# A change to a kernel

A Trainium2 kernel in Tile for eight cores. Each change is traced through the code before it is run; then its result is given, and at the end why.

## The reference

~~~python
import math
import jax, jax.numpy as jnp
from jax import lax
import numpy as np
D_MODEL = 1024
BATCH = 1
SEQ = 512
DEPTH = 2
N_META = 16
N_A = DEPTH // 2
N_B = DEPTH - N_A
N_HEADS = 8
HEAD_DIM = D_MODEL // N_HEADS
D_FF = 2816
CONV_WIDTH = 3
BLOCK = 128
PAD = (-N_META) % BLOCK
LN_EPS = 1e-5
DEEPNORM_ALPHA = (2 * DEPTH) ** 0.25
DEEPNORM_BETA = (8 * DEPTH) ** -0.25
NEG_INF = -1e30
kernel_name = "yoco_shortconv_fox_macaron_deepnorm"
def layer_norm(x, g, b):
    xf = x.astype(jnp.float32)
    mu = jnp.mean(xf, axis=-1, keepdims=True)
    var = jnp.mean(jnp.square(xf - mu), axis=-1, keepdims=True)
    y = (xf - mu) * lax.rsqrt(var + LN_EPS) * g.astype(jnp.float32) + b.astype(jnp.float32)
    return y.astype(x.dtype)
def swiglu(x, wg, wu, wd):
    return (jax.nn.silu(x @ wg) * (x @ wu)) @ wd
def short_conv(x, w_in, w_conv, w_out):
    bgate, cgate, val = jnp.split(x @ w_in, 3, axis=-1)
    u = cgate * val
    y = lax.conv_general_dilated(
        u, w_conv[:, None, :].astype(u.dtype),
        window_strides=(1,), padding=[(CONV_WIDTH - 1, 0)],
        dimension_numbers=("NWC", "WIO", "NWC"),
        feature_group_count=D_MODEL)
    return (bgate * y) @ w_out
def shared_kv(h, kv_w, f_bias):
    bsz, L, _ = h.shape
    kvf = h @ kv_w
    k = kvf[..., :D_MODEL].reshape(bsz, L, N_HEADS, HEAD_DIM)
    v = kvf[..., D_MODEL:2 * D_MODEL].reshape(bsz, L, N_HEADS, HEAD_DIM)
    f_logit = (kvf[..., 2 * D_MODEL:] + f_bias).astype(jnp.float32)
    log_f = jax.nn.log_sigmoid(f_logit)
    pad4 = ((0, 0), (PAD, 0), (0, 0), (0, 0))
    k = jnp.pad(k, pad4).transpose(0, 2, 1, 3)
    v = jnp.pad(v, pad4).transpose(0, 2, 1, 3)
    log_f = jnp.pad(log_f, ((0, 0), (PAD, 0), (0, 0)))
    c = jnp.cumsum(log_f, axis=1).transpose(0, 2, 1)
    return k, v, c
def forgetting_attention(h, w_q, w_o, k, v, c):
    bsz, L, _ = h.shape
    Lp = L + PAD
    n_blocks = Lp // BLOCK
    scale = 1.0 / math.sqrt(HEAD_DIM)
    q = (h @ w_q).reshape(bsz, L, N_HEADS, HEAD_DIM)
    q = jnp.pad(q, ((0, 0), (PAD, 0), (0, 0), (0, 0))).transpose(0, 2, 1, 3)
    k_pos = jnp.arange(Lp)
    def one_block(i):
        start = i * BLOCK
        qb = lax.dynamic_slice_in_dim(q, start, BLOCK, axis=2)
        cq = lax.dynamic_slice_in_dim(c, start, BLOCK, axis=2)
        s = jnp.einsum("bhqd,bhkd->bhqk", qb, k).astype(jnp.float32) * scale
        s = s + cq[..., :, None] - c[..., None, :]
        q_pos = start + jnp.arange(BLOCK)
        mask = (k_pos[None, :] <= q_pos[:, None]) & (k_pos[None, :] >= PAD)
        s = jnp.where(mask, s, NEG_INF)
        p = jax.nn.softmax(s, axis=-1)
        return jnp.einsum("bhqk,bhkd->bhqd", p.astype(v.dtype), v)
    o = lax.map(one_block, jnp.arange(n_blocks))
    o = o.transpose(1, 0, 3, 2, 4).reshape(bsz, Lp, D_MODEL)[:, PAD:]
    return o @ w_o
def setup_float32(seed: int = 0) -> dict:
    key = jax.random.key(0)
    ks = jax.random.split(key, 20)
    f32 = jnp.float32
    def nrm(k, shape, scale):
        return jax.random.normal(k, shape, f32) * scale
    d_s = D_MODEL ** -0.5
    f_s = D_FF ** -0.5
    x = nrm(ks[0], (BATCH, SEQ, D_MODEL), 1.0)
    meta = nrm(ks[1], (N_META, D_MODEL), 1.0)
    ffn1_wg = nrm(ks[2], (DEPTH, D_MODEL, D_FF), d_s)
    ffn1_wu = nrm(ks[3], (DEPTH, D_MODEL, D_FF), d_s)
    ffn1_wd = nrm(ks[4], (DEPTH, D_FF, D_MODEL), f_s * DEEPNORM_BETA)
    ffn2_wg = nrm(ks[5], (DEPTH, D_MODEL, D_FF), d_s)
    ffn2_wu = nrm(ks[6], (DEPTH, D_MODEL, D_FF), d_s)
    ffn2_wd = nrm(ks[7], (DEPTH, D_FF, D_MODEL), f_s * DEEPNORM_BETA)
    ln_gain = 1.0 + nrm(ks[8], (DEPTH, 3, D_MODEL), 0.02)
    ln_bias = nrm(ks[9], (DEPTH, 3, D_MODEL), 0.02)
    conv_w_in = nrm(ks[10], (N_A, D_MODEL, 3 * D_MODEL), d_s)
    conv_w = nrm(ks[11], (N_A, CONV_WIDTH, D_MODEL), CONV_WIDTH ** -0.5)
    conv_w_out = nrm(ks[12], (N_A, D_MODEL, D_MODEL), d_s * DEEPNORM_BETA)
    w_k = nrm(ks[13], (D_MODEL, D_MODEL), d_s)
    w_v = nrm(ks[14], (D_MODEL, D_MODEL), d_s * DEEPNORM_BETA)
    w_f = nrm(ks[15], (D_MODEL, N_HEADS), d_s * 0.5)
    kv_w = jnp.concatenate([w_k, w_v, w_f], axis=1)
    f_bias = 3.0 + nrm(ks[16], (N_HEADS,), 0.5)
    attn_w_q = nrm(ks[17], (N_B, D_MODEL, D_MODEL), d_s)
    attn_w_o = nrm(ks[18], (N_B, D_MODEL, D_MODEL), d_s * DEEPNORM_BETA)
    return {"x": x, "meta": meta,
            "ffn1_wg": ffn1_wg, "ffn1_wu": ffn1_wu, "ffn1_wd": ffn1_wd,
            "ffn2_wg": ffn2_wg, "ffn2_wu": ffn2_wu, "ffn2_wd": ffn2_wd,
            "ln_gain": ln_gain, "ln_bias": ln_bias,
            "conv_w_in": conv_w_in, "conv_w": conv_w, "conv_w_out": conv_w_out,
            "kv_w": kv_w, "f_bias": f_bias,
            "attn_w_q": attn_w_q, "attn_w_o": attn_w_o}
def reference_float32(x, meta, ffn1_wg, ffn1_wu, ffn1_wd, ffn2_wg, ffn2_wu, ffn2_wd,
              ln_gain, ln_bias, conv_w_in, conv_w, conv_w_out, kv_w, f_bias,
              attn_w_q, attn_w_o):
    bsz = x.shape[0]
    h = jnp.concatenate(
        [jnp.broadcast_to(meta.astype(x.dtype)[None], (bsz, N_META, D_MODEL)), x], axis=1)
    k_sh = v_sh = c_sh = None
    for l in range(DEPTH):
        h = layer_norm(DEEPNORM_ALPHA * h + 0.5 * swiglu(h, ffn1_wg[l], ffn1_wu[l], ffn1_wd[l]),
                       ln_gain[l, 0], ln_bias[l, 0])
        if l < N_A:
            mix = short_conv(h, conv_w_in[l], conv_w[l], conv_w_out[l])
        else:
            j = l - N_A
            mix = forgetting_attention(h, attn_w_q[j], attn_w_o[j], k_sh, v_sh, c_sh)
        h = layer_norm(DEEPNORM_ALPHA * h + mix, ln_gain[l, 1], ln_bias[l, 1])
        h = layer_norm(DEEPNORM_ALPHA * h + 0.5 * swiglu(h, ffn2_wg[l], ffn2_wu[l], ffn2_wd[l]),
                       ln_gain[l, 2], ln_bias[l, 2])
        if l == N_A - 1:
            k_sh, v_sh, c_sh = shared_kv(h, kv_w, f_bias)
    return h[:, N_META:]
_drawn_inputs = setup_float32
def setup_float32(seed=0):
    import zlib
    import numpy as np
    out = dict(_drawn_inputs(seed))
    spreads = {}
    factors = {'meta': 10.935, 'f_bias': 26.624, 'attn_w_q': 2.986}
    for name, (base, spread) in spreads.items():
        noise = np.random.default_rng([zlib.crc32(name.encode()), seed]).standard_normal(out[name].shape)
        drawn = base * np.exp(spread * noise) if base else spread * noise
        out[name] = __import__('jax').numpy.asarray(drawn.astype(out[name].dtype))
    for name, factor in factors.items():
        out[name] = (out[name] * factor).astype(out[name].dtype)
    return out
def setup_inputs():
    return {k: jnp.asarray(v).astype(jnp.bfloat16) for k, v in setup_float32(0).items()}
def reference(**inputs):
    out = reference_float32(**{k: v.astype(jnp.float32) for k, v in inputs.items()})
    return jax.tree.map(lambda v: v.astype(jnp.bfloat16), out)
~~~

## The kernel

This version passes the check below. Parts that the changes do not touch are left out, as marked.

~~~python
from concourse import mybir
import concourse.bass as bass
from concourse.masks import make_identity, make_causal_mask
CORES = ("core_a", "core_b", "hbm")
def input_shard_spec():
    return {
        "ffn1_wg": (None, None, CORES),
        "ffn1_wu": (None, None, CORES),
        "ffn1_wd": (None, CORES, None),
        "ffn2_wg": (None, None, CORES),
        "ffn2_wu": (None, None, CORES),
        "ffn2_wd": (None, CORES, None),
        "conv_w": (None, None, CORES),
        "conv_w_out": (None, CORES, None),
        "attn_w_q": (None, None, CORES),
        "attn_w_o": (None, CORES, None),
        "f_bias": (CORES,),
    }
GROUPS = [list(range(8))]
ALPHA = 4.0 ** 0.25
EPS = 1e-5
FT = ((0, 128), (128, 128), (256, 96))
SEED = -1.8343391965361263e-20
C3, CA, CB, CC = -0.31380043, 2.525840348338506, -1.675495131029699, 2.764005295886142
DG = ((0, 3), (3, 6), (6, 8))
NCH = 4
T0 = (0, 144, 272, 400)
NS = (144, 128, 128, 128)
NT0 = (18, 16, 16, 16, 8)
LAST = ((0, 0, 16), (1, 0, 16), (2, 0, 16), (3, 0, 8), (3, 8, 8))
KT = [(0, 16), (16, 144), (144, 272), (272, 400), (400, 528)]
BANKS = {"mm": 4, "ln": 1, "tr": 2, "wm": 1}
LOAD_START = 15.0
LOAD_DUTY = 0.42
WARM = 0.8
LNMM = False
NSEMS = 12
KSPLIT = (0,)
def PS(li, c):
    return int(li < 5 or c < 3)
def SW(li, c):
    return c > 0 if li < 3 else li == 3 or c < 3
def DSPLIT(li, c):
    return False
def RS(li, c):
    return False
def PR(li, c):
    return -ORDER[li, c]
ORDER = {(li, c): li * 4 + c for li in (0, 1, 2, 2.6, 3, 4, 5) for c in range(5)}
ORDER.update({(6 + li, c): li * 4 + c for li in range(6) for c in range(5)})
class Plan:
    COLL = (0.65, 0.35)
    def __init__(self):
        self.ops = []
        self.last_w = {}
        self.readers = {}
        self.cur = 0
    def bank(self, kind):
        return {"kind": kind, "ops": [], "tile": None}
    def op(self, eng, dur, fn, r=(), w=(), b=(), prio=None, table=None, release=0.0, kind=None):
        i = len(self.ops)
        deps = set()
        for k in r:
            deps |= self.last_w.get(k, set())
            self.readers.setdefault(k, set()).add(i)
        for k in w:
            deps |= self.last_w.get(k, set()) | self.readers.get(k, set())
            self.last_w[k] = {i}
            self.readers[k] = set()
        deps.discard(i)
        for x in b:
            x["ops"].append(i)
        engs = (eng,) if isinstance(eng, str) else eng
        self.ops.append(dict(i=i, engs=engs, dur=dur, fn=fn, deps=deps, b=b, prio=self.cur if prio is None else prio, table=table, release=release, kind=kind, w=list(w)))
        return i
# ... lines 76 to 110 left out
        def alloc_at(o):
            t = 0.0
            for x in o["b"]:
                if "slot" not in x:
                    f = [s for s in slots[x["kind"]] if s is not None]
                    if not f:
                        return None
                    t = max(t, min(f))
            return t
# ... lines 120 to 163 left out
        return sorted(range(n), key=lambda i: (start[i], i))
def kernel(tc, ins, outs):
# ... lines 166 to 169 left out
    A = mybir.ActivationFunctionType
    Op = mybir.AluOpType
    X = mybir.AxisListType.X
    V = nc.vector
    S = nc.scalar
    G = nc.gpsimd
# ... lines 176 to 178 left out
        def matmul(self, *a, **k):
            self.last = nc.tensor.matmul(*a, **k)
        def transpose(self, *a, **k):
            self.last = nc.tensor.transpose(*a, **k)
    T = PE()
    SYNC = mybir.DependencyInfo(mybir.DependencyClass.Sync, mybir.DependencyReason.DATA)
    RSQ = (
# ... lines 186 to 191 left out
    P = Plan()
    op = P.op
    def mmt(n, cols):
        return n * max(0.027, cols * 0.000514)
    def ev(cols, rate=0.96):
        return {"ACT": 0.06 + cols / 1200, "DVE": 0.065 + cols / rate / 1000}
    def vt_(cols, rate=0.96):
        return 0.065 + cols / rate / 1000
    with (
        tc.tile_pool(name="w", bufs=1) as wp,
        tc.tile_pool(name="act", bufs=1) as ap,
        tc.tile_pool(name="ps", bufs=1, space=bass.MemoryType.PSUM) as pp,
    ):
        made = {}
        def at(shape, dt, name):
            if name not in made:
                made[name] = ap.tile(shape, dt, name=name)
            return made[name]
        banks = {k: [pp.tile([128, 8, 128], bf, name=f"tr{i}") if k == "tr" else pp.tile([128, 512], f32, name=f"{k}{i}") for i in range(c)]
                 for k, c in BANKS.items()}
        def B(x):
            return banks[x["kind"]][x["slot"]]
        pid = nc.sync.partition_id()
        pidg = nc.gpsimd.partition_id()
        def evac(dst, src, eng):
            if eng == "ACT":
                S.copy(dst, src)
            else:
                V.tensor_copy(dst, src)
        EV = ("ACT", "DVE")
        load_clock = [0.0]
        def load(key, us, dst, src, late=True):
            rel = 1.2
            if late:
                rel = LOAD_START + load_clock[0] / LOAD_DUTY
                load_clock[0] += us
            i = op("DMA", us, lambda e: nc.sync.dma_start(out=dst(), in_=src()), w=[key], kind="load", release=rel)
            P.ops[i]["prio"] = -100 - i / 1000
            P.ops[i]["late"] = late
        xs = wp.tile([128, 4, 1024], bf, name="xs")
        xm = wp.tile([16, 1024], bf, name="xm")
        lnp_raw = wp.tile([48, 2, 128], bf, name="lnp_raw")
        cw_raw = wp.tile([128, 3], bf, name="cw_raw")
        fb_raw = wp.tile([128, 1], bf, name="fb_raw")
        W = {}
        def load_w(name, l, cols, late=True, key=None):
            t = wp.tile([128, 8, cols], bf, name=f"{name}_{l}")
            src = lambda: ins[name][l].rearrange("(k p) f -> p k f", p=128)
            n = (4 if late else 2) if cols > 128 else 1
            for a in range(n):
                ks = slice(a * 8 // n, (a + 1) * 8 // n)
                load((name, l, a), cols * 8 / 1310 / n, lambda ks=ks: t[:, ks], lambda ks=ks: src()[:, ks], late)
            return t, [(name, l, a) for a in range(n)]
        def load_wd(name, l, late=True):
            t = wp.tile([128, 3, 1024], bf, name=f"{name}_{l}")
            if not late:
                load((name, l, 0), 1.58, lambda: t[:, 0:2], lambda: ins[name][l, 0:256].rearrange("(k p) d -> p k d", p=128), late)
                load((name, l, 1), 0.6, lambda: t[0:96, 2], lambda: ins[name][l, 256:352], late)
                return t, [(name, l, 0), (name, l, 1)]
            for k, (f0, fn) in enumerate(FT):
                load((name, l, k), 0.6 if k == 2 else 0.79, lambda k=k, fn=fn: t[0:fn, k], lambda f0=f0, fn=fn: ins[name][l, f0:f0 + fn])
            return t, [(name, l, k) for k in range(3)]
        def load_cols(name, src, offs, tot):
            t = wp.tile([128, 8, tot], bf, name=name)
            b = 0
            for i, (o, n) in enumerate(offs):
                load((name, i), 1.46 if n > 1 else 0.45, lambda b=b, n=n: t[:, :, b:b + n],
                     lambda o=o, n=n: src.rearrange("(k p) c -> p k c", p=128)[:, :, bass.ds(pid * n + o, n)])
                b += n
            return t, [(name, i) for i in range(len(offs))]
        def load_row(name):
            t = wp.tile([128, 1024], bf, name="r_" + name)
            load((name, 0), 0.8, lambda: t[:], lambda: ins[name][0])
            return t, [(name, 0)]
        def xload(c):
            load(("xs", c), 0.78, lambda: xs[:, c], lambda: ins["x"][0, c * 128:(c + 1) * 128], False)
        load(("xm",), 0.09, lambda: xm[:], lambda: ins["meta"][:, :], False)
        xload(0)
        W["g", 0, 1] = load_w("ffn1_wg", 0, 352, False)
        xload(1)
        W["u", 0, 1] = load_w("ffn1_wu", 0, 352, False)
        load(("lnp0",), 0.07, lambda: lnp_raw[:, 0], lambda: ins["ln_gain"][:, :, :].rearrange("l s (k p) -> (l s k) p", p=128), False)
        load(("lnp1",), 0.07, lambda: lnp_raw[:, 1], lambda: ins["ln_bias"][:, :, :].rearrange("l s (k p) -> (l s k) p", p=128), False)
        xload(2)
        W["d", 0, 1] = load_wd("ffn1_wd", 0, False)
        xload(3)
        load(("cw_raw",), 0.17, lambda: cw_raw[:], lambda: ins["conv_w"][0].rearrange("j c -> c j"), False)
        load(("fb_raw",), 0.06, lambda: fb_raw[:], lambda: ins["f_bias"][None, :].to_broadcast([128, 1]), False)
        wcin, wcin_k = load_cols("wcin", ins["conv_w_in"][0], ((1024, 128), (2048, 128), (0, 128)), 384)
        wcout, wcout_k = load_row("conv_w_out")
        for s in ("g", "u"):
            W[s, 0, 2] = load_w("ffn2_w" + s, 0, 352)
        W["d", 0, 2] = load_wd("ffn2_wd", 0)
        wkv, wkv_k = load_cols("wkv", ins["kv_w"], ((0, 128), (1024, 128), (2048, 1)), 257)
        for s in ("g", "u"):
            W[s, 1, 1] = load_w("ffn1_w" + s, 1, 352)
# ... lines 288 to 293 left out
        ident = wp.tile([128, 128], bf, name="ident")
        make_identity(nc, ident[:])
        onesd = wp.tile([128, 128], bf, name="onesd")
        V.memset(onesd[:], 1.0 / 1024)
        gexp = wp.tile([128, 2, 48, 18], bf, name="gexp")
        cdiag = wp.tile([128, 3, 128], bf, name="cdiag")
        cmask = wp.tile([128, 128], bf, name="cmask")
        utri = wp.tile([128, 128], f32, name="utri")
        onesf = wp.tile([128, 128], f32, name="onesf")
        ones3 = wp.tile([3, 128], bf, name="ones3")
        fg = wp.tile([128, 6, 5], f32, name="fg")
        pre = wp.tile([128, 6], f32, name="pre")
        fc = wp.tile([128, 5, 3], bf, name="fc")
        fb = wp.tile([128, 1], f32, name="fb")
        ubuf = wp.tile([128, 2 + 528], bf, name="ubuf")
        lng = wp.tile([128, 2, 48], bf, name="lng")
        cw = wp.tile([128, 3], f32, name="cw")
        s5 = wp.tile([1, 1], bf, name="s5")
        kT = wp.tile([128, 528], bf, name="kT")
        vt = wp.tile([128, 5, 128], bf, name="vt")
        ct = wp.tile([3, 528], bf, name="ct")
        op("ACT", 0.06, lambda e: S.activation(s5[0:1, 0:1], ident[0:1, 0:1], A.Silu), w=["s5"], table=("silu",))
        wb = P.bank("mm")
        for _ in range(14):
            op("PE", 0.215, lambda e: [T.matmul(B(wb)[:, 0:128], lhsT=onesd[:], rhs=onesd[:], start=True, stop=True) for _ in range(2)], b=[wb], release=0.8, prio=-200)
        def setup():
            x = P.bank("tr")
            def tr(e):
                for j in range(2):
                    T.transpose(B(x)[:, j, 0:48], lnp_raw[:, j], ident[0:48, 0:48])
            op("PE", 0.15, tr, r=[("lnp0",), ("lnp1",)], w=["lngp"], b=[x])
            op("DVE", 0.2, lambda e: V.tensor_copy(lng[:], B(x)[:, 0:2, 0:48]), r=["lngp"], w=["lng"], b=[x])
            for li in range(6):
# ... lines 327 to 332 left out
                    def cd(e):
                        G.memset(ubuf[:, 0:2], 0.0)
                        for j in range(3):
                            G.tensor_scalar(out=cdiag[:, j], in0=ident[:], scalar1=cw[:, j:j + 1], scalar2=None, op0=Op.mult)
                    op("POOL", 1.0, cd, r=["cw"], w=["cdiag"])
            def rest(e):
                make_causal_mask(nc, cmask[:], -1e30)
                G.memset(onesf[:], 1.0)
                G.memset(utri[:], 1.0)
                G.affine_select(out=utri[:], in_=utri[:], compare_op=Op.is_ge, fill=0.0, base=0, pattern=[[1, 128]], channel_multiplier=-1)
                G.memset(ones3[:], 1.0)
                G.memset(fg[:, 0], 1e30)
                G.memset(pre[:, 0:1], 0.0)
                G.tensor_copy(fb[:], fb_raw[:])
            op("POOL", 4.0, rest, r=[("fb_raw",)], w=["consts"])
        def transpose_in(c, dst, parts):
            for src, key, lo, n in parts:
                for a in (0, 4):
                    x = P.bank("tr")
                    def tr(e, src=src, n=n, x=x, a=a):
                        for k in range(4):
                            T.transpose(B(x)[:, k, 0:n], src[:, (a + k) * 128:(a + k + 1) * 128], ident[0:n, 0:n])
                    op("PE", 0.27 if n > 16 else 0.11, tr, r=[key], w=[("trx", c, a, lo)], b=[x])
                    op(EV, ev(4 * n, 1.6), lambda e, a=a, lo=lo, n=n, x=x: evac(dst[:, a:a + 4, lo:lo + n], B(x)[:, 0:4, 0:n], e),
                       r=[("trx", c, a, lo)], w=[("h", c, a, lo)], b=[x])
        class Rows:
            def __init__(self, tile, flat, keys, lo=0):
                self.tile, self.flat, self.lo, self.keys = tile, flat, lo, keys
            def rhs(self, k):
                return self.tile[:, k, self.lo:] if self.flat else self.tile[:, :, k, :]
        def mm8(x, lo, n, lhs, h, rows=128, ks=range(8), first=True):
            def f(e):
                for k in ks:
                    T.matmul(B(x)[0:rows, lo:lo + n], lhsT=lhs(k), rhs=h.rhs(k), start=(k == 0 and first), stop=(k == 7), skip_group_check=len(ks) < 8)
            return f
        def down(c, li, wfn, wk, rhs, rk, ks, N, nt):
            part = at([128, 64 * NT0[c]], bf, f"part{c}")[:, 0:64 * nt].rearrange("p (s k t) -> p s k t", s=8, k=8)
            for gi, (d0, d1) in enumerate(DG):
                x = P.bank("mm")
                def mm(e, d0=d0, d1=d1, x=x, ks=ks, first=True):
                    for d in range(d0, d1):
                        for i, (k, kn) in enumerate(ks):
                            T.matmul(B(x)[:, (d - d0) * N:(d - d0 + 1) * N], lhsT=wfn(k, kn, d), rhs=rhs[0:kn, k], start=(first and d == d0 and i == 0), stop=(k == last), skip_group_check=True)
                m = d1 - d0
                last = ks[-1][0]
                if len(ks) == 3 and DSPLIT(li, c):
                    op("PE", mmt(m * 2, N), lambda e, mm=mm: mm(e, ks=ks[0:2]), r=wk + rk[0:1], w=[("dm", c, gi)], b=[x])
                    op("PE", mmt(m, N), lambda e, mm=mm: mm(e, ks=ks[2:3], first=False), r=wk + rk[1:2] + [("dm", c, gi)], w=[("dn", c, gi)], b=[x])
                else:
                    op("PE", mmt(m * len(ks), N), mm, r=wk + rk, w=[("dn", c, gi)], b=[x])
                op(EV, ev((d1 - d0) * N), lambda e, d0=d0, d1=d1, x=x: evac(
                    part[:, :, d0:d1].rearrange("p s d t -> p d s t"),
                    B(x)[:, 0:(d1 - d0) * N].rearrange("p (d s t) -> p d s t", s=8, t=nt), e),
                    r=[("dn", c, gi)], w=[("part", c, gi)], b=[x])
            return part
        def third(c, l, wg, wu, wk, h, act, x):
            f0, fn = FT[2]
            def mm(e):
                for k in range(8):
                    for j, w in enumerate((wg, wu)):
                        T.matmul(B(x)[:, j * fn:(j + 1) * fn], lhsT=h.rhs(k), rhs=w[:, k, f0:f0 + fn], start=(k == 0 and j == 0), stop=(k == 7), skip_group_check=True)
            op("PE", mmt(16, fn), mm, r=wk + h.keys, w=[("p2", c)], b=[x])
            sg = at([128, fn], bf, f"sgt{c}")
            at_ = at([128, fn], bf, f"actt{c}")
            gp, up = (lambda: B(x)[:, 0:fn]), (lambda: B(x)[:, fn:2 * fn])
            if l == 0:
                op("ACT", 0.06 + fn / 1200, lambda e: S.activation(sg[:], gp(), A.Silu), r=[("p2", c)], w=[("sgt", c)], b=[x], table=("silu",))
            else:
                th = at([128, fn], f32, f"tht{c % 2}")
                op("ACT", 0.06 + fn / 1200, lambda e: S.activation(th[:], gp(), A.Tanh, scale=0.5), r=[("p2", c)], w=[("tht", c % 2)], b=[x], table=("silu", "exp"))
                op("DVE", vt_(fn), lambda e: V.scalar_tensor_tensor(out=sg[:], in0=th[:], scalar=1.0, in1=gp(), op0=Op.add, op1=Op.mult),
                   r=[("p2", c), ("tht", c % 2)], w=[("sgt", c)], b=[x])
            op("DVE", vt_(fn), lambda e: V.scalar_tensor_tensor(out=at_[:], in0=sg[:], scalar=0.5 if l == 0 else 0.25, in1=up(), op0=Op.mult, op1=Op.mult),
               r=[("p2", c), ("sgt", c)], w=[("actt", c)], b=[x])
            t = P.bank("tr")
            op("PE", 0.066, lambda e: T.transpose(B(t)[0:fn, 0], at_[:], ident[:]), r=[("actt", c)], w=[("act2", c)], b=[t])
            op(EV, ev(128, 1.6), lambda e: evac(act[0:fn, 2], B(t)[0:fn, 0], e), r=[("act2", c)], w=[("act", c, 1)], b=[t])
        def ffn(c, li, l, s, h, N, nt):
            P.cur = PR(li, c)
# ... lines 412 to 414 left out
            th = at([128, 3, N], f32, f"th{c % 2}_{N}") if l == 1 else None
            xg, xu, x2 = P.bank("mm"), P.bank("mm"), P.bank("mm")
            place = {("g", 0): (xg, 0), ("g", 1): (xg, N), ("u", 0): (xu, 0), ("u", 1): (xu, N), ("g", 2): (x2, 0), ("u", 2): (x2, N)}
            swap = SW(li, c)
            for nm, i in (("g", 0), ("g", 1), ("u", 0), ("u", 1), ("g", 2), ("u", 2))[0:4 if swap else 6]:
                w, wk = (wg, wgk) if nm == "g" else (wu, wuk)
                f0, fn = FT[i]
                x, lo = place[nm, i]
                lhs = lambda k, w=w, f0=f0, fn=fn: w[:, k, f0:f0 + fn]
                if li or c not in KSPLIT:
                    op("PE", mmt(8, N), mm8(x, lo, N, lhs, h, fn), r=wk + h.keys, w=[("p" + nm, c, i)], b=[x])
                    continue
                for a in range(2):
                    first = lo == 0
                    r = [("q" + nm, c, i)] if a else [] if first else [("qg", c, i - 1 if i < 2 else i)] if nm == "g" or i == 2 else [("qu", c, 0)]
                    op("PE", mmt(4, N), mm8(x, lo, N, lhs, h, fn, range(4 * a, 4 * a + 4), first), r=[wk[a]] + [y for y in h.keys if y[2] == 4 * a] + r,
                       w=[("p" + nm if a else "q" + nm, c, i)], b=[x])
            if swap:
                third(c, l, wg, wu, wgk + wuk, h, act, x2)
            for pi, (p, a, b) in enumerate(((128, 0, 2), (96, 2, 3))[0:1 if swap else 2]):
                cols = (b - a) * N
                fl = lambda t, p=p, a=a, b=b: t[0:p, a:b].rearrange("p a n -> p (a n)")
                for nm in "gu":
                    x, lo = place[nm, a]
                    pk = [("p" + nm, c, i) for i in range(a, b)]
                    src = lambda x=x, p=p, lo=lo, cols=cols: B(x)[0:p, lo:lo + cols]
                    if nm == "u":
                        op("DVE", vt_(cols), lambda e, src=src, fl=fl: V.scalar_tensor_tensor(
                            out=fl(act), in0=fl(sg), scalar=0.5 if l == 0 else 0.25, in1=src(), op0=Op.mult, op1=Op.mult),
                            r=pk + [("sg", c, pi)], w=[("act", c, pi)], b=[x])
                    elif l == 0:
                        op("ACT", 0.06 + cols / 1200, lambda e, src=src, fl=fl: S.activation(fl(sg), src(), A.Silu),
                           r=pk, w=[("sg", c, pi)], b=[x], table=("silu",))
                    else:
                        op("ACT", 0.06 + cols / 1200, lambda e, src=src, fl=fl: S.activation(fl(th), src(), A.Tanh, scale=0.5),
                           r=pk, w=[("th", c % 2, pi)], b=[x], table=("silu", "exp"))
                        op("DVE", vt_(cols), lambda e, src=src, fl=fl: V.scalar_tensor_tensor(
                            out=fl(sg), in0=fl(th), scalar=1.0, in1=src(), op0=Op.add, op1=Op.mult),
                            r=pk + [("th", c % 2, pi)], w=[("sg", c, pi)], b=[x])
            return down(c, li, lambda k, kn, d: wd[0:kn, k, d * 128:(d + 1) * 128], wdk, act, [("act", c, 0), ("act", c, 1)],
                        [(i, fn) for i, (_, fn) in enumerate(FT)], N, nt)
        def exchange(c, nt, dst, src, r, w, tile, part=None, **pat):
            sem = sems[2 * c + ("repeat" in pat)]
            rs = "reduce" in pat
            def go(e):
                inc = cc.remote_dma_broadcast_einops(dst(), src(), remote_sem=sem, **pat)
                cc.wait_inc(sem, inc, acquire=[tile[:]], acquire_for_writing=[part] if rs else [])
            if not rs:
# ... lines 463 to 466 left out
            def tell(e):
                inc = cc.remote_dma_broadcast_einops(word[:], part[0:16, 0, :, 0], remote_sem=told, repeat="R p f -> S p R f")
                cc.wait_inc(told, inc, acquire=[word[:], part])
            op("DMA", 0.05, tell, r=r, w=[("word", c)], kind="coll")
            op("NET", 0.05, go, r=r + [("word", c)], w=w + r, kind="rs")
        def reduce_ln(c, li, part, nt, hres, hk, final=False):
# ... lines 473 to 475 left out
            y = yy[:, :, 0]
            x = P.bank("mm" if LNMM or (li == 5 and c >= 3) else "ln")
            pk = [("part", c, g) for g in range(3)]
            if RS(li, c):
                recv = RSUM[c]
                exchange(c, nt, lambda: recv[:, 0:n], lambda: part.rearrange("p s k t -> p (s k t)"), pk, [("rsum", c)], recv, part,
                         reduce="R p (S f) -> S p f", op=Op.add)
                op("DVE", vt_(n), lambda e: V.scalar_tensor_tensor(
                    out=y, in0=hres, scalar=ALPHA, in1=recv[:, 0:n].rearrange("p (k t) -> p k t", k=8), op0=Op.mult, op1=Op.add),
                   r=[("rsum", c), hk], w=[("y", c)])
            else:
                recv = RECV[c]
                exchange(c, nt, lambda: recv[:, :, 0:n], lambda: part.rearrange("p s k t -> p s (k t)"), pk, [("recv", c)], recv,
                         rearrange="R p S f -> S p R f")
                m = 8
                for _ in range(PS(li, c)):
                    m //= 2
                    op("DVE", vt_(m * n, 1.92), lambda e, m=m: V.tensor_tensor(out=recv[:, 0:m, 0:n], in0=recv[:, 0:m, 0:n], in1=recv[:, m:2 * m, 0:n], op=Op.add),
                       r=[("recv", c)], w=[("recv", c)])
                def sm8(e):
                    for r in range(m):
                        T.matmul(B(x)[:, 0:n], lhsT=ident[:], rhs=recv[:, r, 0:n], start=(r == 0), stop=(r == m - 1))
                op("PE", mmt(m, n), sm8, r=[("recv", c)], w=[("sum", c)], b=[x])
                op("DVE", vt_(n), lambda e: V.scalar_tensor_tensor(
                    out=y, in0=hres, scalar=ALPHA, in1=B(x)[:, 0:n].rearrange("p (k t) -> p k t", k=8), op0=Op.mult, op1=Op.add),
                   r=[("sum", c), hk], w=[("y", c)], b=[x])
            def sq(e):
                if e == "ACT":
                    S.activation(yy[:, :, 1], y, A.Square)
                else:
                    V.tensor_tensor(out=yy[:, :, 1], in0=y, in1=y, op=Op.mult)
            op(("DVE", "ACT"), vt_(n, 1.9), sq, r=[("y", c)], w=[("y2", c)])
            st = lambda a, b: B(x)[:, 160 + a * nt:160 + b * nt]
            def stats(e):
                for k in range(8):
                    T.matmul(st(0, 2), lhsT=onesd[:], rhs=yy[:, k].rearrange("p a t -> p (a t)"), start=(k == 0), stop=(k == 7))
            op("PE", mmt(8, 2 * nt), stats, r=[("y", c), ("y2", c)], w=[("st", c)], b=[x])
            sm = at([128, 8, nt], f32, f"sm{c}_{nt}")
            bc = lambda a: a.unsqueeze(1).to_broadcast([128, 8, nt])
            z = at([128, 2, 8, nt], bf, f"z{c}_{nt}")
            gk = lambda j: gexp[:, j, li * 8:(li + 1) * 8, 0:nt]
            K = lambda *a: [("lnk", c) + (i,) for i in a]
            op("ACT", 0.07, lambda e: S.activation(sm[:, 0], st(0, 1), A.Square), r=[("st", c)], w=K("m2"), b=[x])
            op("DVE", 0.09, lambda e: V.scalar_tensor_tensor(out=sm[:, 1], in0=st(1, 2), scalar=EPS, in1=sm[:, 0], op0=Op.add, op1=Op.subtract),
               r=[("st", c)] + K("m2"), w=K("v"), b=[x])
            op("DVE", vt_(n), lambda e: V.tensor_tensor(out=z[:, 0], in0=y, in1=bc(st(0, 1)), op=Op.subtract), r=[("st", c), ("y", c)], w=K("z0"), b=[x])
            op("DVE", 0.085, lambda e: V.tensor_scalar(out=sm[:, 2].bitcast(i32), in0=sm[:, 1].bitcast(i32), scalar1=1, scalar2=-1,
                                                      op0=Op.logical_shift_right, op1=Op.bitwise_xor), r=K("v"), w=K("r"))
            op("DVE", vt_(n, 1.9), lambda e: V.tensor_tensor(out=z[:, 1], in0=z[:, 0], in1=gk(0), op=Op.mult), r=K("z0") + [("gexp", 0, li)], w=K("z1"))
            for o_, a, sc, b, p0, p1, rr, ww in RSQ:
                op("DVE", 0.09, lambda e, o_=o_, a=a, sc=sc, b=b, p0=p0, p1=p1: V.scalar_tensor_tensor(
                    out=sm[:, o_], in0=sm[:, a], scalar=sc, in1=sm[:, b], op0=p0, op1=p1), r=K(*rr), w=K(ww))
            zr = at([128, 8, nt], bf, f"zr{c}_{nt}")
            op("DVE", vt_(n), lambda e: V.scalar_tensor_tensor(out=zr[:], in0=bc(sm[:, 5]), scalar=SEED * C3, in1=z[:, 1], op0=Op.mult, op1=Op.mult),
               r=K("rs", "z1"), w=K("zr"))
            if not final:
                hs = at([128, 8, nt], bf, f"hs{c}_{li % 2}_{nt}")
                op("DVE", vt_(n, 1.9), lambda e: V.tensor_tensor(out=hs[:], in0=zr[:], in1=gk(1), op=Op.add),
                   r=K("zr") + [("gexp", 1, li)], w=[("hs", c, li % 2)])
                return hs
            o = at([128, nt, 4, 2], bf, f"of{c}")
            op("DVE", vt_(n), lambda e: V.tensor_tensor(out=o[:].rearrange("p t k j -> p (k j) t"), in0=zr[:], in1=gk(1), op=Op.add),
               r=K("zr") + [("gexp", 1, li)], w=[("o", c)])
            return o
        def gather(c, li, hs, nt, flat=False):
            if flat:
                hT = HFLAT[c]
                dst, pat = hT[:, :, 0:8 * nt].rearrange("p k (r t) -> p k r t", r=8), "R p k t -> S p k R t"
                key = ("hF", c)
            else:
                hT = HT[c, li % 2]
                dst, pat = hT[:, :, :, 0:nt], "R p k t -> S p R k t"
                key = ("hT", c, li % 2)
            exchange(c, nt, lambda: dst, lambda: hs[:], [("hs", c, li % 2)], [key], hT, repeat=pat)
            return Rows(hT[:, :, 0:8 * nt] if flat else hT if nt == NT0[c] else hT[:, :, :, 0:nt], flat, [key])
        def conv(c, li, h, N, nt):
            P.cur = PR(li, c)
            t0 = T0[c]
            sb = at([128, 2, N], bf, f"cv{c}")
            xs_ = [P.bank("mm") for _ in range(3)]
            for j in range(3):
                op("PE", mmt(8, N), mm8(xs_[j], 0, N, lambda k, j=j: wcin[:, k, j * 128:(j + 1) * 128], h), r=[wcin_k[j]] + h.keys, w=[("cp", c, j)], b=[xs_[j]])
                if j == 1:
                    op("DVE", vt_(N), lambda e: V.tensor_tensor(out=ubuf[:, 2 + t0:2 + t0 + N], in0=sb[:, 0], in1=B(xs_[1])[:, 0:N], op=Op.mult),
                       r=[("cs", c, 0), ("cp", c, 1)], w=[("ub", c)], b=[xs_[1]])
                else:
                    op(EV, ev(N), lambda e, j=j: evac(sb[:, j // 2], B(xs_[j])[:, 0:N], e), r=[("cp", c, j)], w=[("cs", c, j // 2)], b=[xs_[j]])
            x = P.bank("mm")
            def taps(e):
                for j in range(3):
                    T.matmul(B(x)[:, 0:N], lhsT=cdiag[:, j], rhs=ubuf[:, t0 + j:t0 + j + N], start=(j == 0), stop=(j == 2))
            op("PE", mmt(3, N), taps, r=["cdiag", ("ub", c)] + ([("ub", c - 1)] if c else []), w=[("cy", c)], b=[x])
            zc = at([128, 1, N], bf, f"zc{c}")
            op("DVE", vt_(N), lambda e: V.tensor_tensor(out=zc[:, 0], in0=sb[:, 1], in1=B(x)[:, 0:N], op=Op.mult), r=[("cs", c, 1), ("cy", c)], w=[("zc", c)], b=[x])
            return down(c, li, lambda k, kn, d: wcout[:, d * 128:(d + 1) * 128], wcout_k, zc, [("zc", c)], [(0, 128)], N, nt)
        def kv(c, h, N):
            P.cur = PR(2.6, c)
            x = P.bank("mm")
            op("PE", mmt(8, N), mm8(x, 0, N, lambda k: wkv[:, k, 0:128], h), r=[wkv_k[0]] + h.keys, w=[("pk", c)], b=[x])
            op(EV, ev(N), lambda e: evac(kT[:, T0[c]:T0[c] + N], B(x)[:, 0:N], e), r=[("pk", c)], w=[("kT", c)], b=[x])
            tiles = [(0, 0, 16), (1, 16, 144)] if c == 0 else [(c + 1, 0, 128)]
            for j, a, b in tiles:
                y = P.bank("mm")
                def mm(e, a=a, b=b, y=y):
                    for k in range(8):
                        T.matmul(B(y)[0:b - a, 0:129], lhsT=h.tile[:, k, a:b], rhs=wkv[:, k, 128:257], start=(k == 0), stop=(k == 7))
                op("PE", mmt(8, 129), mm, r=wkv_k[1:] + h.keys, w=[("pv", j)], b=[y])
                op("DVE", 0.07, lambda e, a=a, b=b, j=j, y=y: V.tensor_scalar(
                    out=fg[0:b - a, 0, j:j + 1], in0=B(y)[0:b - a, 128:129], scalar1=fb[0:b - a, 0:1], scalar2=None, op0=Op.add),
                   r=[("pv", j), "consts"], w=[("fcol", j)], b=[y])
                op(EV, ev(128), lambda e, a=a, b=b, j=j, y=y: evac(vt[0:b - a, j], B(y)[0:b - a, 0:128], e), r=[("pv", j)], w=[("vt", j)], b=[y])
        def forget(j0, j1):
            n = j1 - j0
            t = fg[:, :, j0:j1]
            x, y = P.bank("mm"), P.bank("tr")
            F = lambda *a: [("f", i, j0) for i in a]
            op("DVE", 0.08, lambda e: V.scalar_tensor_tensor(out=t[:, 1], in0=t[:, 0], scalar=-1.0, in1=t[:, 0], op0=Op.mult, op1=Op.max),
               r=[("fcol", j) for j in range(j0, j1)], w=F(1))
            op("ACT", 0.1, lambda e: S.activation(t[:, 2], t[:, 1], A.Exp, scale=-1.0), r=F(1), w=F(2), table=("exp",))
            def y0(e):
                V.tensor_scalar(out=t[:, 3], in0=t[:, 2], scalar1=-0.306852819, scalar2=1.0, op0=Op.mult, op1=Op.add)
                V.tensor_tensor(out=t[:, 3], in0=t[:, 3], in1=t[:, 2], op=Op.mult)
            op("DVE", 0.3, y0, r=F(2), w=F(3))
            op("ACT", 0.1, lambda e: S.activation(t[:, 1], t[:, 3], A.Exp), r=F(3), w=F(1, 8), table=("exp",))
            def halley(e):
                V.scalar_tensor_tensor(out=t[:, 4], in0=t[:, 2], scalar=1.0, in1=t[:, 1], op0=Op.add, op1=Op.subtract)
                V.scalar_tensor_tensor(out=t[:, 5], in0=t[:, 2], scalar=1.0, in1=t[:, 1], op0=Op.add, op1=Op.add)
                V.reciprocal(t[:, 5], t[:, 5])
                V.scalar_tensor_tensor(out=t[:, 3], in0=t[:, 0], scalar=0.0, in1=t[:, 3], op0=Op.min, op1=Op.subtract)
                V.scalar_tensor_tensor(out=t[:, 4], in0=t[:, 4], scalar=-2.0, in1=t[:, 5], op0=Op.mult, op1=Op.mult)
                V.tensor_tensor(out=t[:, 4], in0=t[:, 4], in1=t[:, 3], op=Op.add)
            op("DVE", 1.1, halley, r=F(2, 3, 8), w=F(4))
            op("DVE", 0.08, lambda e: V.tensor_tensor_scan(out=pre[:, j0 + 1:j1 + 1], data0=onesf[:, 0:n], data1=t[:, 4], initial=pre[:, j0:j0 + 1], op0=Op.mult, op1=Op.add),
               r=F(4) + ["consts", ("pre", j0)], w=[("pre", j1)])
            def cum(e):
                T.matmul(B(x)[:, j0:j1], lhsT=utri[:], rhs=t[:, 4], start=True, stop=False)
                T.matmul(B(x)[:, j0:j1], lhsT=onesf[:], rhs=pre[:, j0:j1], start=False, stop=True)
            op("PE", 0.5, cum, r=["consts", ("pre", j1)] + F(4), w=F(5), b=[x])
            def chain(e):
                ps = B(x)[:, j0:j1]
                V.tensor_scalar(out=fc[:, j0:j1, 0], in0=ps, scalar1=-1.0, scalar2=None, op0=Op.mult)
                V.scalar_tensor_tensor(out=t[:, 5], in0=ps, scalar=-1.0, in1=fc[:, j0:j1, 0], op0=Op.mult, op1=Op.subtract)
                V.tensor_copy(fc[:, j0:j1, 1], t[:, 5])
                V.tensor_tensor(out=fc[:, j0:j1, 2], in0=t[:, 5], in1=fc[:, j0:j1, 1], op=Op.subtract)
            op("DVE", 0.8, chain, r=F(5), w=F(6), b=[x])
            def tr(e):
                for j in range(j0, j1):
                    T.transpose(B(y)[0:3, j - j0], fc[:, j], ident[:])
            op("PE", 0.07 * n, tr, r=F(6), w=F(7), b=[y])
            def out_(e):
                a = j0
                if j0 == 0:
                    V.tensor_copy(ct[:, 0:16], B(y)[0:3, 0, 0:16])
                    a = 1
                V.tensor_copy(ct[:, KT[a][0]:KT[j1 - 1][1]].rearrange("p (j t) -> p j t", t=128), B(y)[0:3, a - j0:n])
            op("DVE", vt_(128 * n) + (0.08 if j0 == 0 else 0), out_, r=F(7), w=[("ct", j) for j in range(j0, j1)], b=[y])
        def attn(c, li, h, nt):
            P.cur = PR(li, c)
            N = 128
# ... lines 635 to 644 left out
            for gi, js in enumerate(groups):
                sc = P.bank("mm")
                lo, hi = KT[js[0]][0], KT[js[-1]][1]
                def score(e, sc=sc, lo=lo, hi=hi, js=js):
                    T.matmul(B(sc)[:, 0:hi - lo], lhsT=qT[:], rhs=kT[:, lo:hi], start=True, stop=False, skip_group_check=True)
                    T.matmul(B(sc)[:, 0:hi - lo], lhsT=ones3[:], rhs=ct[:, lo:hi], start=False, stop=js[-1] != nj - 1, skip_group_check=True)
                    if js[-1] == nj - 1:
                        T.matmul(B(sc)[:, hi - lo - 128:hi - lo], lhsT=ident[:], rhs=cmask[:], start=False, stop=True, skip_group_check=True)
                op("PE", mmt(1, 2 * (hi - lo)) + 0.27, score, r=[("qT", c), "consts"] + [("ct", j) for j in js] + [("kT", max(0, j - 1)) for j in js], w=[("sc", c, gi)], b=[sc])
                op("DVE", vt_(hi - lo), lambda e, sc=sc, lo=lo, hi=hi, gi=gi: V.tensor_reduce(
                    out=sm[:, gi:gi + 1], in_=B(sc)[:, 0:hi - lo], axis=X, op=Op.max, negate=True), r=[("sc", c, gi)], w=[("mx", c, gi)], b=[sc])
# ... lines 656 to 659 left out
                op("DVE", 0.07, lambda e: V.tensor_tensor(out=sm[:, 2:3], in0=sm[:, 0:1], in1=sm[:, 1:2], op=Op.min), r=[("mx", c, 0), ("mx", c, 1)], w=[("mx", c, 2)])
# ... lines 661 to 666 left out
            def norm(e):
                if two:
                    V.tensor_tensor(out=sm[:, 5:6], in0=sm[:, 3:4], in1=sm[:, 4:5], op=Op.add)
                V.reciprocal(sm[:, 6:7], sm[:, 5:6] if two else sm[:, 3:4])
                V.tensor_scalar(out=p[:, 0:nk], in0=p[:, 0:nk], scalar1=sm[:, 6:7], scalar2=None, op0=Op.mult)
            op("DVE", 0.75 if two else 0.5, norm, r=pk, w=[("pn", c)])
            t = P.bank("tr")
            pT = at([128, 5, 128], bf, f"pT{c}")
            def tr(e):
                for j in range(nj):
                    a, b = KT[j]
                    T.transpose(B(t)[0:b - a, j], p[:, a:b], ident[:])
            op("PE", mmt(nj, 128) + 0.2, tr, r=[("pn", c)], w=[("pt", c)], b=[t])
            op("ACT", 0.17, lambda e: S.copy(pT[0:16, 0], B(t)[0:16, 0]), r=[("pt", c)], w=[("pT", c, 0)], b=[t])
            op("DVE", vt_(128 * (nj - 1)), lambda e: V.tensor_copy(pT[:, 1:nj], B(t)[:, 1:nj]), r=[("pt", c)], w=[("pT", c, 1)], b=[t])
            po = P.bank("mm")
            def pv(e):
                for j in range(nj):
                    kn = KT[j][1] - KT[j][0]
                    T.matmul(B(po)[:, 0:128], lhsT=vt[0:kn, j], rhs=pT[0:kn, j], start=(j == 0), stop=(j == nj - 1))
# ... lines 687 to 690 left out
        def emit(p, o, c, t0, nt):
            t = P.bank("tr")
            m = 4 * nt
            def tr(e):
                for j in range(2):
                    T.transpose(B(t)[0:m, j], o[:, :, :, j].rearrange("p t k -> p (t k)"), ident[:])
# ... lines 697 to 704 left out
        CS = range(NCH)
        RECV = [wp.tile([128, 8, 8 * nt], bf, name=f"recv{c}") for c, nt in enumerate(NT0)]
        HT = {(c, li % 2): wp.tile([128, 8, 8, NT0[c]], bf, name=f"hT{c}_{li}") for c in CS for li in (0, 3)}
        HFLAT = [wp.tile([128, 8, NS[c]], bf, name=f"hF{c}") for c in CS]
        OD = [W["g", 0, 1][0], W["u", 0, 1][0], W["g", 0, 2][0], W["u", 0, 2][0], W["g", 1, 1][0]]
        RSUM = [wp.tile([128, 8 * NT0[c]], bf, name=f"rsum{c}") for c in CS]
# ... lines 711 to 713 left out
        FLAGS = [wp.tile([16, 8, 8], bf, name=f"word{c}") for c in CS]
        shared = [t[:] for t in OD + RECV + RSUM + FLAGS + list(HT.values()) + HFLAT]
        parts_ = [at([128, 64 * NT0[c]], bf, f"part{c}")[:] for c in range(5)]
        with tc.collective(replica_groups=GROUPS, shared_outs=shared, shared_ins=parts_, sems=NSEMS) as cc:
# ... lines 718 to 780 left out
            ET = mybir.EngineType
            with tc.manual_schedule(engines={ET.PE, ET.DVE, ET.Activation, ET.SP}):
                for _, i in posts:
# ... lines 784 to 787 left out
                    if o.get("late") and T.last is not None:
                        tc.add_manual_dep(r.ins, T.last.ins.name, SYNC, reason="weights stay out of the way of exchanges")
~~~

## The check

Each version is built for the chip and then run in the instruction-level simulator with its race detector on. The run must end, and the outputs must be finite and agree with the reference within bounds. A version can fail by a data race, a semaphore race, a deadlock, NaN or inf, wrong values, a read of memory that it has not written, or a refusal by the build. The simulator fills memory that was never written with NaN and refuses most reads of bytes that still belong to an earlier tile. Tile gives a tile its slot at its first write; tiles of one tag take their slots in the order in which the code first writes them, while other ready work may be reordered; a deadlock over slots is found when the kernel is built.

## Change 1, to the kernel above

~~~diff
--- before.py
+++ after.py
@@ -237,7 +237,7 @@
         def load_w(name, l, cols, late=True, key=None):
             t = wp.tile([128, 8, cols], bf, name=f"{name}_{l}")
             src = lambda: ins[name][l].rearrange("(k p) f -> p k f", p=128)
-            n = (4 if late else 2) if cols > 128 else 1
+            n = 4 if cols > 128 else 1
             for a in range(n):
                 ks = slice(a * 8 // n, (a + 1) * 8 // n)
                 load((name, l, a), cols * 8 / 1310 / n, lambda ks=ks: t[:, ks], lambda ks=ks: src()[:, ks], late)
@@ -255,17 +255,22 @@
             t = wp.tile([128, 8, tot], bf, name=name)
             b = 0
             for i, (o, n) in enumerate(offs):
-                load((name, i), 1.46 if n > 1 else 0.45, lambda b=b, n=n: t[:, :, b:b + n],
-                     lambda o=o, n=n: src.rearrange("(k p) c -> p k c", p=128)[:, :, bass.ds(pid * n + o, n)])
+                m = 2 if n > 1 else 1
+                for a in range(m):
+                    ks = slice(a * 8 // m, (a + 1) * 8 // m)
+                    load((name, i, a), 0.73 if n > 1 else 0.45, lambda b=b, n=n, ks=ks: t[:, ks, b:b + n],
+                         lambda o=o, n=n, ks=ks: src.rearrange("(k p) c -> p k c", p=128)[:, ks, bass.ds(pid * n + o, n)])
                 b += n
-            return t, [(name, i) for i in range(len(offs))]
+            return t, [[(name, i, a) for a in range(2 if n > 1 else 1)] for i, (_, n) in enumerate(offs)]
         def load_row(name):
             t = wp.tile([128, 1024], bf, name="r_" + name)
             load((name, 0), 0.8, lambda: t[:], lambda: ins[name][0])
             return t, [(name, 0)]
         def xload(c):
-            load(("xs", c), 0.78, lambda: xs[:, c], lambda: ins["x"][0, c * 128:(c + 1) * 128], False)
-        load(("xm",), 0.09, lambda: xm[:], lambda: ins["meta"][:, :], False)
+            for a in (0, 4):
+                d = slice(a * 128, (a + 4) * 128)
+                load(("xs", c, a), 0.39, lambda d=d: xs[:, c, d], lambda d=d: ins["x"][0, c * 128:(c + 1) * 128, d], False)
+        load(("xm", 0), 0.09, lambda: xm[:], lambda: ins["meta"][:, :], False)
         xload(0)
         W["g", 0, 1] = load_w("ffn1_wg", 0, 352, False)
         xload(1)
@@ -352,7 +357,7 @@
                     def tr(e, src=src, n=n, x=x, a=a):
                         for k in range(4):
                             T.transpose(B(x)[:, k, 0:n], src[:, (a + k) * 128:(a + k + 1) * 128], ident[0:n, 0:n])
-                    op("PE", 0.27 if n > 16 else 0.11, tr, r=[key], w=[("trx", c, a, lo)], b=[x])
+                    op("PE", 0.27 if n > 16 else 0.11, tr, r=[key + ((0,) if n == 16 else (a,))], w=[("trx", c, a, lo)], b=[x])
                     op(EV, ev(4 * n, 1.6), lambda e, a=a, lo=lo, n=n, x=x: evac(dst[:, a:a + 4, lo:lo + n], B(x)[:, 0:4, 0:n], e),
                        r=[("trx", c, a, lo)], w=[("h", c, a, lo)], b=[x])
         class Rows:
@@ -424,11 +429,11 @@
                 if li or c not in KSPLIT:
                     op("PE", mmt(8, N), mm8(x, lo, N, lhs, h, fn), r=wk + h.keys, w=[("p" + nm, c, i)], b=[x])
                     continue
-                for a in range(2):
+                for a in range(4):
                     first = lo == 0
-                    r = [("q" + nm, c, i)] if a else [] if first else [("qg", c, i - 1 if i < 2 else i)] if nm == "g" or i == 2 else [("qu", c, 0)]
-                    op("PE", mmt(4, N), mm8(x, lo, N, lhs, h, fn, range(4 * a, 4 * a + 4), first), r=[wk[a]] + [y for y in h.keys if y[2] == 4 * a] + r,
-                       w=[("p" + nm if a else "q" + nm, c, i)], b=[x])
+                    r = [("q" + nm, c, i, a - 1)] if a else [] if first else [("qg", c, i - 1 if i < 2 else i, 0)] if nm == "g" or i == 2 else [("qu", c, 0, 0)]
+                    op("PE", mmt(2, N), mm8(x, lo, N, lhs, h, fn, range(2 * a, 2 * a + 2), first), r=[wk[a]] + [y for y in h.keys if y[2] == a // 2 * 4] + r,
+                       w=[("q" + nm, c, i, a) if a < 3 else ("p" + nm, c, i)], b=[x])
             if swap:
                 third(c, l, wg, wu, wgk + wuk, h, act, x2)
             for pi, (p, a, b) in enumerate(((128, 0, 2), (96, 2, 3))[0:1 if swap else 2]):
@@ -504,7 +509,7 @@
                     S.activation(yy[:, :, 1], y, A.Square)
                 else:
                     V.tensor_tensor(out=yy[:, :, 1], in0=y, in1=y, op=Op.mult)
-            op(("DVE", "ACT"), vt_(n, 1.9), sq, r=[("y", c)], w=[("y2", c)])
+            op(("DVE", "ACT"), {"DVE": vt_(n, 1.9), "ACT": 0.075 + n / 1000}, sq, r=[("y", c)], w=[("y2", c)])
             st = lambda a, b: B(x)[:, 160 + a * nt:160 + b * nt]
             def stats(e):
                 for k in range(8):
@@ -554,7 +559,7 @@
             sb = at([128, 2, N], bf, f"cv{c}")
             xs_ = [P.bank("mm") for _ in range(3)]
             for j in range(3):
-                op("PE", mmt(8, N), mm8(xs_[j], 0, N, lambda k, j=j: wcin[:, k, j * 128:(j + 1) * 128], h), r=[wcin_k[j]] + h.keys, w=[("cp", c, j)], b=[xs_[j]])
+                op("PE", mmt(8, N), mm8(xs_[j], 0, N, lambda k, j=j: wcin[:, k, j * 128:(j + 1) * 128], h), r=wcin_k[j] + h.keys, w=[("cp", c, j)], b=[xs_[j]])
                 if j == 1:
                     op("DVE", vt_(N), lambda e: V.tensor_tensor(out=ubuf[:, 2 + t0:2 + t0 + N], in0=sb[:, 0], in1=B(xs_[1])[:, 0:N], op=Op.mult),
                        r=[("cs", c, 0), ("cp", c, 1)], w=[("ub", c)], b=[xs_[1]])
@@ -571,7 +576,7 @@
         def kv(c, h, N):
             P.cur = PR(2.6, c)
             x = P.bank("mm")
-            op("PE", mmt(8, N), mm8(x, 0, N, lambda k: wkv[:, k, 0:128], h), r=[wkv_k[0]] + h.keys, w=[("pk", c)], b=[x])
+            op("PE", mmt(8, N), mm8(x, 0, N, lambda k: wkv[:, k, 0:128], h), r=wkv_k[0] + h.keys, w=[("pk", c)], b=[x])
             op(EV, ev(N), lambda e: evac(kT[:, T0[c]:T0[c] + N], B(x)[:, 0:N], e), r=[("pk", c)], w=[("kT", c)], b=[x])
             tiles = [(0, 0, 16), (1, 16, 144)] if c == 0 else [(c + 1, 0, 128)]
             for j, a, b in tiles:
@@ -579,7 +584,7 @@
                 def mm(e, a=a, b=b, y=y):
                     for k in range(8):
                         T.matmul(B(y)[0:b - a, 0:129], lhsT=h.tile[:, k, a:b], rhs=wkv[:, k, 128:257], start=(k == 0), stop=(k == 7))
-                op("PE", mmt(8, 129), mm, r=wkv_k[1:] + h.keys, w=[("pv", j)], b=[y])
+                op("PE", mmt(8, 129), mm, r=wkv_k[1] + wkv_k[2] + h.keys, w=[("pv", j)], b=[y])
                 op("DVE", 0.07, lambda e, a=a, b=b, j=j, y=y: V.tensor_scalar(
                     out=fg[0:b - a, 0, j:j + 1], in0=B(y)[0:b - a, 128:129], scalar1=fb[0:b - a, 0:1], scalar2=None, op0=Op.add),
                    r=[("pv", j), "consts"], w=[("fcol", j)], b=[y])
~~~

### Trace

1. The diff, hunk by hunk.
 - `load_w`: early loads wider than 128 columns go from 2 DMAs to 4. This touches tiles `ffn1_wg_0` and `ffn1_wu_0`, and keys `(name, l, a)`.
 - `load_cols`: each 128-column block is loaded by two DMAs over k halves. Keys become `(name, i, a)`, and a list of lists is returned.
 - `xload`: two 512-column DMAs per chunk, with keys `("xs", c, 0)` and `("xs", c, 4)`. The meta key becomes `("xm", 0)`.
 - `transpose_in`: the read key gains a suffix.
 - `ffn`: the split of chunk 0 goes from two pieces of 4 k to four pieces of 2 k, in PSUM banks `xg`, `xu`, `x2`.
 - `reduce_ln`: the duration of `sq` becomes a dict.
 - `conv`, `kv`: the key lists follow the new shape.
 No shape, pool tag, collective semaphore or SBUF size changes.

2. `load_w`. With `n = 4`, a = 0..3 gives `ks` = 0:2, 2:4, 4:6, 6:8, so all eight k rows are written once. The returned list holds four keys. At 128 columns `n` stays 1. Late loads already had n = 4. `down` uses `load_wd`, which is not touched.

3. `load_cols`. For n = 128, m = 2: a = 0 gives 0:4 and a = 1 gives 4:8. The destination is `t[:, ks, b:b + n]` and the source is sliced with the same `ks` and the same `bass.ds(pid * n + o, n)`. Both are `[128, 4, 128]`. For `wkv`'s third block n = 1, m = 1, `ks` = 0:8, so the key is `(“wkv”, 2, 0)`. The returned list uses `range(2 if n > 1 else 1)`, which gives exactly the keys written. The lambdas bind `b`, `n`, `o` and `ks` by default arguments, so a deferred call does not see loop leftovers. `load_clock` advances by 0.73 + 0.73 = 1.46, as before.
 The partition dimension stays dim 0 with 128 rows, so the Trainium skill's rule that a DMA may step partitions only in dim 0 is kept.

4. Is any user of these lists still expecting a flat one? `conv` reads `wcin_k[j] + h.keys`, list plus list. `kv` reads `wkv_k[0] + h.keys` for columns 0:128, and `wkv_k[1] + wkv_k[2] + h.keys` for columns 128:257. These are two, then two plus one keys, covering each column used. `wcout_k` comes from `load_row` and remains flat. Part of the loading is left out; `attn_w_q` is sharded by core, so its columns need no `pid` offset there, but that call is not printed.

5. `xload`. `d` = 0:512, then 512:1024; the source has the same slice and `c` is the function's own argument. Transposes with a = 0 read `src` columns 0..511, and those with a = 4 read columns 512..1023. Each key therefore matches its bytes.

6. Could `key + ...` make a name that nobody writes? The length n tells the two cases apart. Chunk 0 has NS 144 = 16 meta + 128 of x, and chunks 1..3 have 128 each. The old keys written were `("xm",)` and `("xs", c)`, so those are what `parts` carries. n = 16 gives `("xm", 0)` for both a = 0 and a = 4, and the whole `xm` is one DMA under that key. n = 128 gives `("xs", c, 0)` or `("xs", c, 4)`. All are written. The lines building `parts` are left out; the sizes leave only this division.

7. `ffn` for li = 0, c = 0, N = 144. `SW(0, 0)` is `c > 0`, False, so all six (nm, i) pairs run. k ranges are 0:2, 2:4, 4:6, 6:8, with `wk[a]` covering exactly those rows. `h.keys` are filtered by `y[2] == a // 2 * 4`: a = 0, 1 give 0, and a = 2, 3 give 4. Rows k = 0..3 come from the a = 0 transposes and k = 4..7 from the others, both `lo` values included.

8. Accumulation flags. `start=(k == 0 and first)`: for g0 it is True only in piece 0 at k = 0, lo = 0. Piece 1 starts at k = 2, so no start. g1 at lo = 144 has `first` False and never starts; its cleared bits come from g0's start. Does g1 stay behind that start? Its piece 0 reads `("qg", 0, 0, 0)`, which g0's piece 0 writes as `("q" + nm, c, i, a)`. The names agree.
 u1: `("qu", c, 0, 0)`, written by u0 piece 0. u2: nm is u and i == 2, so it reads `("qg", c, 2, 0)`, written by g2 piece 0; both sit in `x2`. u0 and g2 have lo = 0 and are themselves first. Every second group waits for the single start in its bank.

9. Can a start fall between another group's pieces and lose sums? The skill's PSUM page says a second start in the same bank and quadrants makes an open group overwrite. Here there is one start per bank, and the two groups use disjoint columns (0..143 and 144..287) and the same row counts (128, or 96 in `x2`). Interleaving pieces is harmless. TensorE matmuls complete in program order, as the skill states.

10. Chain and final key. Piece 1 reads `("q", ..., 0)`, piece 2 reads 1, piece 3 reads 2. Piece 3 writes `("p" + nm, c, i)`, the name the Silu and multiply read. `stop` is set at k = 7, in piece 3 only, and `skip_group_check` is on because `len(ks)` is 2. A bank's `ops` list holds all pieces, so its slot lasts until the last reader.

11. Could the four `mm` banks now be held in a cycle? Chunk 0 wants `xg`, `xu`, `x2`. g weights arrive before `xs` 1, u after it, `xs` 2 after u. Chunk 0 takes `xg` and `x2` from g pieces; chunk 1 can take one bank for its g. When the first quarter of u lands, chunk 0 alone can take `xu`, since chunk 1's u operations need all four keys. Silu then frees both `xg` banks without needing u. Chunk 0 therefore gets its third bank sooner than with halves. The scheduler body is partly left out, so the exact order is unseen.

12. `sq` duration. `ev` already passes dicts keyed "ACT" and "DVE" for a two-engine operation, and the new dict has both keys. Both branches of `sq` existed. `A.Square` on ScalarE is already used for `m2` without a table request. The skill's ScalarE page does not name Square among the fillers present in every set, but that use does not change in kind.

13. Exchanges. Collective semaphores, tiles and patterns are untouched. A next write to `RECV[c]` still depends on gathered `hs` from all cores, which follows their reads of `recv`. `HT` still alternates by `li % 2`. Shifted durations alter order only among operations whose dependencies are kept.

14. Weighing. Every renamed key has a writer with the same name and bytes. The riskiest new access is g1's piece 0 in the bank that g0 starts; `r = ... ("qg", c, i - 1 if i < 2 else i, 0)` closes it. What remains is an unseen reader of an old key or a scheduling surprise. The forecast is a pass.

Verdict before the run: it passes the check (chance of passing: 88 in 100).

### Result

The version passed the check.

## Why change 1 passed

A near version produced NaN or inf:

~~~text
concourse.bass_interp.WorkerFailure: Worker process crashed during simulation: 1 (exit code 1), 2 (exit code 1), 3 (exit code 1), 4 (exit code 1), 5 (exit code 1), 6 (exit code 1), 7 (exit code 1), 8 (exit code 1)
Worker 1 raised bass_rust.NonfiniteError: tr0_108 has 65536 nan elements, 100%
(The other workers' errors are in this exception's `raised`, and on stderr.)
~~~

From that version to this one:

~~~diff
--- before.py
+++ after.py
@@ -270,5 +270,5 @@
             for a in (0, 4):
                 d = slice(a * 128, (a + 4) * 128)
-                load(("xs", c, a), 0.39, lambda: xs[:, c, d], lambda: ins["x"][0, c * 128:(c + 1) * 128, d], False)
+                load(("xs", c, a), 0.39, lambda d=d: xs[:, c, d], lambda d=d: ins["x"][0, c * 128:(c + 1) * 128, d], False)
         load(("xm", 0), 0.09, lambda: xm[:], lambda: ins["meta"][:, :], False)
         xload(0)
~~~

The easiest place to break was `xload`. Its lambdas are stored by `op` and called later, when the instructions are issued. The loop rebinds `d` for `a = 0` and then `a = 4`, so a lambda that reads `d` freely sees only the last value, `slice(512, 1024)`. The line `lambda d=d: xs[:, c, d]` fixes each half when the lambda is made; `c` is safe because it is the argument of that call of `xload`.

The near version lacked `d=d` in both lambdas. Both DMAs of a chunk then moved columns 512..1023, and columns 0..511 of `xs` were never written, though key `("xs", c, 0)` counted as loaded. The simulator fills unwritten memory with NaN. The transposes with `a = 0` read `src[:, (a + k) * 128:(a + k + 1) * 128]` for k = 0..3, which is the unwritten half, into a `tr` bank. The message names `tr0_108` with 65536 NaN elements, 100%: 128 × 4 × 128 = 65536, one such group of four transposes. The message does not name the source, but that count and the only differing lines fit it.

The deciding rule, late binding of a closure's free name, comes from the code's language. The other new loops bind their slices too: `ks=ks` in `load_cols`.

On a chip. No chip run of this version is shown, and a pass in the simulator leaves that open.

The trace in hindsight. The forecast was right. Step 5 looked at the deciding place: it gave the slices "0:512, then 512:1024" and tied each key to its bytes. It mentioned only that `c` is the function's argument, not that `d=d` binds the slice; step 3 made that check for `load_cols` alone, so the closing reason at the riskiest line was left unsaid. Step 14 named g1's start order instead as the riskiest access.

Step 3 is true of the two lambdas taken together where it says "The lambdas bind `b`, `n`, `o` and `ks` by default arguments": the destination binds `b`, `n`, `ks` and the source `o`, `n`, `ks`, which are the loop variables that each one uses.

Steps 4, 6 and 11 leaned on left-out lines: the `attn_w_q` load, the building of `parts`, the scheduler. The pass settles the doubts over key names and a bank deadlock.

To carry over. When a load is split in a loop and its access patterns sit in lambdas called later, check that every loop variable used, the new slice included, is bound as a default argument in both the destination and the source.
